# A change to a kernel

A Trainium2 kernel in raw Bass. Each change is traced through the code before it is run; then its result is given, and at the end why.

## The inputs

From the reference program:

~~~python
D_MODEL = 1024
BATCH = 1
SEQ = 256
DEPTH = 2
N_MIXERS = 4
D_FF = 2816
N_MOD = 9
EPS = 1e-6
Q_BLOCK = 128
GRID_W = 64
POOL_WINDOWS = (2, 4, 8, 16)
N_POOL = len(POOL_WINDOWS)
POOL_GROUP = D_MODEL // N_POOL
DIFF_HEADS = 8
DIFF_HEAD_DIM = D_MODEL // DIFF_HEADS // 2
DIFF_V_DIM = 2 * DIFF_HEAD_DIM
ROPE_THETA = 500000.0
ROT_DIM = DIFF_HEAD_DIM // 4
GQA_HEADS = 8
GQA_KV_HEADS = 2
GQA_HEAD_DIM = D_MODEL // GQA_HEADS
GQA_GROUP = GQA_HEADS // GQA_KV_HEADS
GQA_Q_DIM = GQA_HEADS * GQA_HEAD_DIM
GQA_KV_DIM = GQA_KV_HEADS * GQA_HEAD_DIM
AXIAL_THETA = 10000.0
AXIAL_DIM = GQA_HEAD_DIM // 2
CONV_WIDTH = 3
DEPTH_2 = 1
A_HEADS = 8
A_HEAD_DIM = 64
A_WIDTH = A_HEADS * A_HEAD_DIM
MOBA_BLOCK = 256
MOBA_TOPK = 3
MOBA_QCHUNK = 32
ROPE_THETA_2 = 10000.0
B_HEADS = 4
B_HEAD_DIM = 128
B_WIDTH = B_HEADS * B_HEAD_DIM
MLSTM_CHUNK = 64
CONV_WIDTH_2 = 4
D_FF_2 = ((8 * D_MODEL + 3 * 256 - 1) // (3 * 256)) * 256
NORM_EPS = 1e-6
IN_WIDTH = sum(IN_SIZES)
def setup_inputs(seed=0):
    out = dict(first_inputs(seed))
    for name, value in second_inputs(seed + 1).items():
        if name != "x":
            out[name + "_2"] = value
    return out
def setup_inputs(seed=0):
    import zlib
    import numpy as np
    out = dict(_drawn_inputs(seed))
    spreads = {}
    factors = {'norm_mix_g_2': 5.071,
     'b_igate_2': 200.0,
     'mlstm_norm_g_2': 23.625,
     'norm_ffn_g_2': 11.063,
     'norm_final_g_2': 21.585}
    for name, (base, spread) in spreads.items():
        noise = np.random.default_rng([zlib.crc32(name.encode()), seed]).standard_normal(out[name].shape)
        drawn = base * np.exp(spread * noise) if base else spread * noise
        out[name] = __import__('jax').numpy.asarray(drawn.astype(out[name].dtype))
    for name, factor in factors.items():
        out[name] = (out[name] * factor).astype(out[name].dtype)
    return out
~~~

## The kernel

This version passes the check below. Parts that the changes do not touch are left out, as marked.

~~~python
import math
from collections import namedtuple
from contextlib import ExitStack
import numpy as np
import concourse.bass as bass
from concourse import mybir
F32 = mybir.dt.float32
F32R = mybir.dt.float32r
ALU = mybir.AluOpType
ACT = mybir.ActivationFunctionType
AX = mybir.AxisListType
P = 128
D = 1024
S = 256
TB = S // P
KT = D // P
# ... lines 17 to 19 left out
BLK = 512
# ... lines 21 to 24 left out
NMOD = 9
MCH = 512
A, B, T, M = 4, 5, 6, 7
# ... lines 28 to 36 left out
class Nth:
    def __init__(self, first, i=None, per=0):
        self.first, self.i, self.per = first, i, per
        self.at = first if i is None else i * per + first
    def back(self, k):
        return self.first - k if self.i is None else self.i * self.per + (self.first - k)
    def lap(self, size):
# ... lines 44 to 48 left out
    def next(self, name):
        n = self.n.get(name, 0)
        self.n[name] = n + 1
        if self.i is None:
            return Nth(n)
        return Nth(n, self.i, self.per[name])
    def seen(self, name):
        n = self.n.get(name, 0)
        return n if self.i is None else self.i * self.per[name] + n
# ... lines 58 to 98 left out
def build(nc, d, out):
    ctx = ExitStack()
    def sb(name, cols, dt=F32, parts=P):
        return ctx.enter_context(nc.sbuf_tensor(name, [parts, cols], dt))
    def sem(name):
        return ctx.enter_context(nc.semaphore(name))
    with ctx:
        ps = ctx.enter_context(nc.psum_tensor("ps", [P, 8, BLK], F32))
# ... lines 107 to 116 left out
        arena = sb("arena", 9984)
        ident = sb("ident", P)
        ones = sb("ones", P)
        cols = sb("cols", 104)
        modb = sb("modb", 2 * NMOD * KT)
        modc = sb("modc", 2 * NMOD * KT)
        scol = sb("scol", KT)
# ... lines 124 to 129 stand in the diff
        xnt = xn[:, :].rearrange("p (t n) -> p t n", t=TB)
        nth = nthi[:, :].rearrange("p (k s) -> p k s", k=KT)
        ntl = ntlo[:, :].rearrange("p (k s) -> p k s", k=KT)
        hth = hthi[:, :].rearrange("p (b k s) -> p b k s", b=2, k=2)
        htl = htlo[:, :].rearrange("p (b k s) -> p b k s", b=2, k=2)
        C_NORM, C_C, C_MIX, C_FFN, C_CONV = 0, 48, 56, 64, 72
# ... lines 136 to 142 left out
        class Arena:
            def __init__(self):
                self.at = 0
            def take(self, n, parts=P):
                self.at += n
                assert self.at <= 9984, self.at
                return arena[0:parts, self.at - n:self.at]
# ... lines 150 to 155 stand in the diff
        row = arena[:, 9984 - D:9984]
        ar = Arena()
        ar.at = 4 * MCH * 2 + MCH + TB * FFW
        padded = ar.take(2 * (S + 16)).rearrange("p (k s) -> p k s", k=2)
        win = [ar.take(2 * (S + 16)).rearrange("p (k s) -> p k s", k=2) for _ in range(2)]
# ... lines 161 to 182 left out
        ar.at = rest
# ... lines 184 to 186 left out
        ar.at = rest
# ... lines 188 to 201 left out
        raw_landed = [sem(f"raw_landed{i}") for i in range(RAW)]
        w_hi, w_lo, w_used = sem("w_hi"), sem("w_lo"), sem("w_used")
        filled = {b: sem(f"filled{b}") for b in (A, B, T, M)}
        drained = {b: sem(f"drained{b}") for b in (A, B, T, M)}
        sums_done = sem("sums_done")
        sums_read = [sem("sums_read0"), sem("sums_read1")]
        silu_done = sem("silu_done")
# ... lines 209 to 220 stand in the diff
            sem("row_landed"), sem("edge_landed"), sem("attn_landed"), sem("mix_landed"), sem("late_landed"))
        consts_set, cact_ready = sem("consts_set"), sem("cact_ready")
        out_done, y_ready = sem("out_done"), sem("y_ready")
        dve_chain, pool_chain, act_chain = sem("dve_chain"), sem("pool_chain"), sem("act_chain")
        pool_diff, pool_hi, pool_lo = sem("pool_diff"), sem("pool_hi"), sem("pool_lo")
        lam_prod, lam_exp = sem("lam_prod"), sem("lam_exp")
        roped = sem("roped")
        top_ready, probs_ready, mix_ready, head_out, out_copied = (
            sem("top_ready"), sem("probs_ready"), sem("mix_ready"), sem("head_out"), sem("out_copied"))
        heads_v, heads_rstd, heads_normed = sem("heads_v"), sem("heads_rstd"), sem("heads_normed")
        conv_in, conv_sum, conv_out, conv_done = sem("conv_in"), sem("conv_sum"), sem("conv_out"), sem("conv_done")
        gated = sem("gated")
        mask_landed, attention_over = sem("mask_landed"), sem("attention_over")
        rows_step, rows_act, rows_done = sem("rows_step"), sem("rows_act"), sem("rows_done")
        hb_ready, den_abs = sem("hb_ready"), sem("den_abs")
        den_ready, decay_in, decay_out = sem("den_ready"), sem("decay_in"), sem("decay_out")
        y_done, merged = sem("y_done"), sem("merged")
        def kn(w, k0, k, c0, n):
            return w.rearrange("(k p) n -> p k n", p=P)[:, k0:k0 + k, c0:c0 + n]
        ffns = [(d["ffn_w_gu"][0, 0], d["ffn_w_down"][0, 0]), (d["ffn_w_gu"][0, 1], d["ffn_w_down"][0, 1]),
# ... lines 241 to 248 stand in the diff
        pool_pieces = [(d["pool_w"].rearrange("g (k p) n -> p (g k) n", p=P), 8)]
        qkv_pieces = pieces_of_matrix(d["diff_w_qkv"], range(0, 3 * D, BLK))
        wo_pieces = pieces_of_matrix(d["diff_w_o"], (0, BLK))
# ... lines 252 to 263 left out
        class Chain:
            def __init__(self, eng, s):
                self.eng, self.s, self.n = eng, s, 0
            def link(self, ins):
                ins.then_inc(self.s, 1)
                self.n += 1
            def wait(self):
                self.eng.wait_ge(self.s, self.n)
# ... lines 272 to 274 left out
        def _(sp):
            n = Tally()
            def free_slot(p):
                if p.i is not None or p.first >= RAW:
                    sp.wait_ge(w_hi, p.back(RAW - 2))
                    sp.wait_ge(w_lo, p.back(RAW - 2))
                s = p.first % RAW
                return raw[:, s * PIECE:(s + 1) * PIECE], raw_landed[s]
            def load_gu(w, j, k0):
                dst, landed = free_slot(n.next("piece"))
                dst = dst.rearrange("p (k g n) -> p k g n", k=4, g=2)
                src = w.rearrange("(k p) (g n) -> p k g n", p=P, g=2)
                for g in range(2):
                    sp.dma_start(dst[:, :, g, :], src[:, k0:k0 + 4, g, bass.ds(j * FFW, FFW)]).then_inc(landed, 16)
            def load_down(w, j):
                dst, landed = free_slot(n.next("piece"))
                dst = dst.rearrange("p (k n) -> p k n", k=2)
                src = w.rearrange("(j k p) n -> p k j n", p=P, k=2)
# ... lines 293 to 295 left out
            def ffn(f):
                gu, down = ffns[f]
# ... lines 298 to 306 left out
                load_down(down, STEPS - 1)
            def matrix(pieces):
                for src, k in pieces:
                    dst, landed = free_slot(n.next("piece"))
                    dst = dst.rearrange("p (k n) -> p k n", k=k)
# ... lines 312 to 317 stand in the diff
            sp.dma_start(prow[64:72, :], d["norm_ffn_g_2"].rearrange("a (k p) -> (a k) p", p=P)).then_inc(prm_landed, 16)
            sp.dma_start(prow[72:104, :], d["conv_w_2"].rearrange("a j (k p) -> (a j k) p", p=P)).then_inc(prm_landed, 16)
            for l in range(2):
                sp.dma_start(brow[l], d["mod_b"][l, :].rearrange("(k p) -> k p", p=P)).then_inc(prm_landed, 16)
            sp.dma_start(ident[:, :], d["ident"]).then_inc(ident_landed, 16)
            sp.dma_start(x, d["x"][0].rearrange("(t p) n -> p t n", p=P)).then_inc(x_landed, 16)
# ... lines 324 to 335 left out
            for t in range(TB):
                sp.wait_ge(y_ready, t + 1)
                sp.dma_start(out[0, t * P:(t + 1) * P, :], xnt[:, t, :]).then_inc(out_done, 16)
            sp.wait_ge(out_done, 16 * TB)
        @block.tensor
        def _(pe):
            n = Tally()
            def piece():
                p = n.next("piece")
                pe.wait_ge(w_lo, p.back(-2))
                s = p.first % RING
                return whi[:, s * PIECE:(s + 1) * PIECE], wlo[:, s * PIECE:(s + 1) * PIECE]
            def bank(b):
                f = n.next(b)
                if f.first:
                    pe.wait_ge(drained[b], f.at)
                return ps[:, b, :]
            def three(o, hi, lo, wh, wl, start, stop):
                pe.matmul(o, hi, wh, start=start, stop=False)
                pe.matmul(o, hi, wl, start=False, stop=False)
                return pe.matmul(o, lo, wh, start=False, stop=stop)
            def turned(t, h, first):
                pe.wait_ge(nt_lo, 4 * first + 2 * t + h + 1)
            def columns(kt, first):
                o = [None, None]
                for h in range(kt // 4):
                    wh, wl = piece()
                    wh = wh.rearrange("p (k n) -> p k n", k=4)
                    wl = wl.rearrange("p (k n) -> p k n", k=4)
                    for t in range(TB):
                        if h == 0:
                            o[t] = bank((A, B)[t])
                        if first is not None:
                            turned(t, h, first)
                        for k in range(4):
                            kk = 4 * h + k
                            mm = three(o[t], nth[:, kk, t * P:(t + 1) * P], ntl[:, kk, t * P:(t + 1) * P],
                                       wh[:, k, :], wl[:, k, :], kk == 0, kk == kt - 1)
                        if t == 0 and h == kt // 4 - 1:
                            mm.then_inc(filled[A], 1)
                    mm.then_inc(w_used, 1)
# ... lines 377 to 379 left out
            def down(par, start, stop, s=None):
                wh, wl = piece()
                wh = wh.rearrange("p (k h n) -> p k h n", k=2, h=2)
                wl = wl.rearrange("p (k h n) -> p k h n", k=2, h=2)
                for t in range(TB):
                    if start:
                        sums_free(t, s)
                    for h in range(2):
                        for k in range(2):
                            mm = three(ps[:, 2 * t + h, :], hth[:, par, k, t * P:(t + 1) * P],
                                       htl[:, par, k, t * P:(t + 1) * P], wh[:, k, h, :], wl[:, k, h, :],
                                       start and k == 0, stop and k == 1)
# ... lines 392 to 397 stand in the diff
                o = bank(T)
                for k in range(2):
                    for t in range(TB):
                        mm = pe.transpose(o[:, (2 * k + t) * P:(2 * k + t + 1) * P],
                                          sil[:, t, k * P:(k + 1) * P], ident[:, :])
                mm.then_inc(filled[T], 1)
            def sum_chunk():
                c = n.next("chunk")
                pe.wait_ge(acc_step, c.at * KT + KT)
                o = bank(M)
# ... lines 408 to 413 stand in the diff
                for h, b in enumerate((M, T)):
                    pe.matmul(bank(b), ones[:, :], xn[:, h * BLK:(h + 1) * BLK], start=True, stop=True)\
                      .then_inc(filled[b], 1)
# ... lines 417 to 440 stand in the diff
                step(1, True)
                if MOD_LOOP[f][2][0]:
                    sum_chunk()
                with pe.Fori(0, (STEPS - 3) // 2) as i:
                    n.enter(i, pe_turn(f))
                    for e in range(2):
                        step(e, False)
# ... lines 448 to 454 stand in the diff
                    gate_rows()
# ... lines 456 to 466 stand in the diff
                wl = wl.rearrange("p (k n) -> p k n", k=KT)
                s = n.next("sums").at
                for t in range(TB):
# ... lines 470 to 476 left out
                    if t == 0:
                        mm.then_inc(sums_done, 1)
                mm.then_inc(w_used, 1)
            def onto_sums(halves, first, k0=0):
                s = n.next("sums").at
                for c in range(2):
                    for h in range(halves):
                        wh, wl = piece()
                        wh = wh.rearrange("p (k n) -> p k n", k=4)
                        wl = wl.rearrange("p (k n) -> p k n", k=4)
                        for t in range(TB):
# ... lines 488 to 490 left out
                            for k in range(4):
                                kk = k0 + 4 * h + k
                                mm = three(ps[:, 2 * t + c, :], nth[:, kk, t * P:(t + 1) * P],
                                           ntl[:, kk, t * P:(t + 1) * P], wh[:, k, :], wl[:, k, :],
                                           h == 0 and k == 0, h == halves - 1 and k == 3)
                            if c == 1 and h == halves - 1 and t == 0:
                                mm.then_inc(sums_done, 1)
# ... lines 498 to 504 stand in the diff
                pe.wait_ge(drained[B], n.seen(B))
                def scores(h):
                    o = bank(T)
                    for i, c0 in enumerate((0, D)):
# ... lines 509 to 511 left out
                    mm.then_inc(filled[T], 1)
                    pe.wait_ge(drained[T], n.seen(T))
                    for c, b in enumerate((A, B)):
# ... lines 515 to 519 left out
                        mm.then_inc(filled[b], 1)
                def mix(h):
# ... lines 522 to 527 left out
                    mm.then_inc(filled[M], 1)
# ... lines 529 to 548 left out
            def second_mix():
                first = n.next("turned").at
                pe.wait_ge(mix_landed, 16 * 4)
                o = bank(M)
                for t in range(TB):
                    for k in range(KT):
# ... lines 555 to 561 stand in the diff
                    pe.wait_ge(conv_in, 2 * b + 2)
                    for t in range(TB):
                        o = bank((T, M)[t])
                        for q in range(4):
                            mm = pe.transpose(o[:, q * P:(q + 1) * P], convin[:, t, q * P:(q + 1) * P], ident[:, :])
                        mm.then_inc(filled[(T, M)[t]], 1)
# ... lines 568 to 571 left out
                for r in range(HA // 2):
# ... lines 573 to 577 left out
                    mm.then_inc(filled[T], 1)
                    pe.wait_ge(drained[T], n.seen(T))
                    for e in range(2):
# ... lines 581 to 584 left out
                        pe.matmul(o[:, P:3 * P], qkTa[rows, P:S], qkTa[rows, S:2 * S], start=True, stop=True)\
                          .then_inc(filled[A], 1)
# ... lines 587 to 590 left out
                        mm.then_inc(filled[M], 1)
# ... lines 592 to 614 left out
                for h in range(HB):
# ... lines 616 to 626 left out
                    pe.matmul(o[:, 129:258], scT[:, S:S + P], vbx[:, 1, h, :], start=False, stop=True)\
                      .then_inc(filled[B], 1)
# ... lines 629 to 632 left out
                first = n.next("turned").at
# ... lines 634 to 641 left out
            def for_b(first):
                wh, wl = piece()
                wh = wh.rearrange("p (k n) -> p k n", k=4)
                wl = wl.rearrange("p (k n) -> p k n", k=4)
                for t in range(TB):
# ... lines 647 to 651 left out
                    if t == 0:
                        mm.then_inc(filled[A], 1)
                mm.then_inc(w_used, 1)
            pe.sem_inc(w_used, 1)
            pe.wait_ge(prm_landed, 16 * 7)
            pe.wait_ge(ident_landed, 16)
            o = bank(A)
            pe.transpose(o[:, 0:NROWS], prow[0:NROWS, :], ident[0:NROWS, 0:NROWS])
# ... lines 660 to 667 stand in the diff
            pool()
            turn_join()
            ffn(1, True)
# ... lines 671 to 681 left out
        def _(act):
            n = Tally()
            own = Chain(act, act_chain)
            def make_hi():
                p = n.next("piece")
                act.wait_ge(raw_landed[p.first % RAW], p.lap(RAW) * 32 + 32)
                if p.i is not None or p.first >= RING:
                    act.wait_ge(w_used, p.back(RING - 2))
# ... lines 690 to 692 left out
            def split(k):
                for _ in range(k):
                    make_hi()
            def full(b):
                f = n.next(b)
                act.wait_ge(filled[b], (n.next("small B") if b == B else f).at + 1)
                return ps[:, b, :]
# ... lines 700 to 715 left out
            def step(par, k, ahead=3):
                steps(None, k, ahead)
                inner_hi(par)
# ... lines 719 to 731 left out
            def join(split_too=True, squared=1):
                n.next("join")
                for t in range(TB):
                    for _ in range(squared):
                        squares(t)
                    for h in range(2):
# ... lines 738 to 741 left out
                        if split_too:
                            act.wait_ge(drained[b], f.at + 1)
                            nc.scalar.activation(nth[:, 4 * h:4 * h + 4, t * P:(t + 1) * P],
                                                 xnt[:, t, h * BLK:(h + 1) * BLK].rearrange("p (k s) -> p k s", k=4),
                                                 ACT.Copy).then_inc(nt_hi, 1)
            def turned_hi():
                for t in range(TB):
                    for h in range(2):
                        o = full(((A, B), (T, M))[t][h])
                        nc.scalar.activation(nth[:, 4 * h:4 * h + 4, t * P:(t + 1) * P],
                                             o.rearrange("p (k s) -> p k s", k=4), ACT.Copy).then_inc(nt_hi, 1)
            def skip_chunks(k):
                for _ in range(k):
                    n.next(M)
# ... lines 756 to 770 left out
                    gate_rows(0.5)
            def pool():
                for g in range(4):
                    act.wait_ge(pool_diff, g + 1)
                    src = win[(g + 1) % 2][:, :, 8:8 + S]
                    nc.scalar.activation(nth[:, 2 * g:2 * g + 2, :], src, ACT.Copy).then_inc(pool_hi, 1)
                gate_rows(1.0)
                split(1)
            def diff_attention():
                for b in range(6):
                    split(2)
                    f = n.next(A)
                    act.wait_ge(filled[A], f.at + 1)
# ... lines 784 to 822 left out
            def second_mix():
# ... lines 824 to 874 left out
                act.wait_ge(filled[T], n.seen(T))
                own.link(nc.scalar.activation(va_rows[0], ps[0:4, T, S:2 * S], ACT.Abs))
                own.wait()
                own.link(nc.scalar.activation(va_rows[0], va_rows[0], ACT.Exp, scale=-1.0))
                own.wait()
# ... lines 880 to 902 left out
                for c in range(2):
                    n.next(A)
                    n.next(B)
                    split(1)
# ... lines 907 to 914 stand in the diff
            join()
            ffn(0, True)
            join(False)
# ... lines 918 to 933 left out
        def _(dve):
# ... lines 935 to 944 left out
            def split(k):
                for _ in range(k):
                    make_lo()
            def full(b):
                f = n.next(b)
                dve.wait_ge(filled[b], (n.next("small B") if b == B else f).at + 1)
                return ps[:, b, :]
            def full_with_piece(b, pieces_behind):
                n.next(b)
                dve.wait_ge(w_used, n.seen("piece") - (pieces_behind - 1))
                return ps[:, b, :]
            def add_chunk():
                c = n.next("chunk")
                for k in range(KT):
                    if k % 4 == 0:
                        dve.wait_ge(mod_landed[k // 4], c.at * 16 + 16)
                    src = mraw[k // 4][:, k % 4, :]
                    if k == 0:
                        e = v.tensor_scalar(acc, src, cact[:, 0:1], None, ALU.mult)
                    else:
                        dve.wait_ge(acc_step, c.at * KT + k)
                        e = v.scalar_tensor_tensor(acc, src, cact[:, k:k + 1], acc, ALU.mult, ALU.add)
                    e.then_inc(acc_step, 1)
            def keep_chunk(at):
# ... lines 969 to 974 stand in the diff
                for t, b in enumerate((A, B)):
                    if t == 0:
                        f = n.next(A)
# ... lines 978 to 984 left out
            def inner_lo(par):
                f = n.next(T)
                dve.wait_ge(ht_hi, n.next("inner").at + 1)
                at = slice(par * BLK, (par + 1) * BLK)
                v.tensor_tensor(htlo[:, at], ps[:, T, :], hthi[:, at].bitcast(F32), ALU.subtract)\
# ... lines 990 to 999 stand in the diff
                turns = (STEPS - 1) // 2 - (f == 4)
                with dve.Fori(0, turns) as i:
                    n.enter(i, {"piece": 6, A: 2, B: 2, T: 2, "silu": 4, "inner": 2,
                                **({M: per, "chunk": per} if per else {})})
# ... lines 1004 to 1024 left out
            def joined(t, gated, by_piece):
                s = n.next("sums 0") if t == 0 else n.next("sums 1")
                if t == 0:
                    dve.wait_ge(sums_done, s.at + 1)
                else:
                    dve.wait_ge(w_used, n.seen("piece") - (by_piece - 1))
                o = ps[:, 2 * t:2 * t + 2, :].rearrange("p b n -> p (b n)")
                if gated:
# ... lines 1033 to 1035 left out
                    v.tensor_tensor(xnt[:, t, :], o, gate[:, :], ALU.mult).then_inc(sums_read[t], 1)
# ... lines 1037 to 1039 left out
                else:
                    v.tensor_tensor(x[:, t, :], x[:, t, :], o, ALU.add).then_inc(sums_read[t], 1)
                    dve.wait_ge(sums_read[t], s.at + 1)
            def join(g_cols, shift=None, scale=None, sums=True, gated=True, by_piece=2, split_too=True,
                     final=False):
                if scale is not None:
                    own.link(v.scalar_tensor_tensor(scol[:, :], scale, 1.0, g_cols, ALU.add, ALU.mult))
                    own.wait()
                    g_cols = scol[:, :]
                for t in range(TB):
                    if sums:
                        joined(t, gated, by_piece)
                        if gated:
                            own.wait()
# ... lines 1054 to 1057 left out
                    if final:
                        r, nx = n.next("rstd"), n.next("x")
                        if t == 0:
                            dve.wait_ge(row_landed, 32)
                        dve.wait_ge(rstd_done, r.at + 1)
# ... lines 1063 to 1071 stand in the diff
                        for q in range(4):
                            k = 4 * h + q
                            e = v.tensor_scalar(xnt[:, t, k * P:(k + 1) * P], o[:, q * P:(q + 1) * P],
                                                g_cols[:, k:k + 1], None if shift is None else shift[:, k:k + 1],
                                                ALU.mult, *(() if shift is None else (ALU.add,)))
                        e.then_inc(drained[b], 1)
                    if split_too:
                        for h in range(2):
                            dve.wait_ge(nt_hi, n.next("turned half").at + 1)
                            at = nth[:, 4 * h:4 * h + 4, t * P:(t + 1) * P]
                            v.tensor_tensor(ntl[:, 4 * h:4 * h + 4, t * P:(t + 1) * P],
                                            xnt[:, t, h * BLK:(h + 1) * BLK].rearrange("p (k s) -> p k s", k=4),
                                            at.bitcast(F32), ALU.subtract).then_inc(nt_lo, 1)
            def turned_lo():
                for t in range(TB):
                    for h in range(2):
# ... lines 1088 to 1091 left out
                        dve.wait_ge(nt_hi, n.next("turned half").at + 1)
                        v.tensor_tensor(ntl[:, 4 * h:4 * h + 4, t * P:(t + 1) * P],
                                        ps[:, b, :].rearrange("p (k s) -> p k s", k=4),
                                        nth[:, 4 * h:4 * h + 4, t * P:(t + 1) * P].bitcast(F32), ALU.subtract)\
                         .then_inc(nt_lo, 1)
                        v.engine_nop().then_inc(drained[b], 1)
            def pool():
# ... lines 1099 to 1101 left out
                for g, w in enumerate(WINDOWS):
                    own.wait()
# ... lines 1104 to 1106 left out
                    own.wait()
                    src, lo, hi = padded, 1, S + 16
                    own.link(v.tensor_tensor(win[0][:, :, 1:hi], src[:, :, 0:hi - 1], src[:, :, 1:hi], ALU.add))
                    for j in range(1, g + 1):
                        m = 1 << (j - 1)
                        src, dst = win[(j - 1) % 2], win[j % 2]
                        lo, hi = lo + m, hi - m
                        own.wait()
                        own.link(v.tensor_tensor(dst[:, :, lo:hi], src[:, :, lo - m:hi - m], src[:, :, lo + m:hi + m],
                                                 ALU.add))
                    own.wait()
# ... lines 1118 to 1124 left out
                    own.wait()
                    diff = win[(g + 1) % 2][:, :, 8:8 + S]
                    v.scalar_tensor_tensor(diff, o[:, :, 8:8 + S], 1.0 / w, padded[:, :, 8:8 + S],
                                           ALU.mult, ALU.subtract).then_inc(pool_diff, 1)
                    dve.wait_ge(pool_hi, g + 1)
# ... lines 1130 to 1135 stand in the diff
                dve.wait_ge(drained[M], n.seen(M))
                dve.wait_ge(drained[T], n.seen(T))
                dve.wait_ge(row_landed, 16)
                own.link(v.tensor_tensor(gate[:, :], gate[:, :], row, ALU.mult))
                own.wait()
            def diff_attention():
# ... lines 1142 to 1150 left out
                own.wait()
# ... lines 1152 to 1155 left out
                own.wait()
                own.link(v.tensor_scalar(lam[:, 5:6], lam[:, 4:5], LAM_INIT, None, ALU.subtract))
                own.wait()
# ... lines 1159 to 1195 left out
            def second_mix():
# ... lines 1197 to 1208 left out
                for b in range(2):
# ... lines 1210 to 1220 left out
                    for q in range(4):
# ... lines 1222 to 1228 left out
                        for j in range(4):
                            tap = cols[:, C_CONV + 8 * j + k:C_CONV + 8 * j + k + 1]
                            src = pad[:, j:j + S]
# ... lines 1232 to 1344 left out
                for t in range(TB):
                    s = n.next("sums 0") if t == 0 else n.next("sums 1")
                    if t == 0:
                        dve.wait_ge(sums_done, s.at + 1)
                    else:
                        dve.wait_ge(w_used, n.seen("piece") - 1)
# ... lines 1351 to 1354 left out
                for c in range(2):
# ... lines 1356 to 1364 left out
                    own.wait()
# ... lines 1366 to 1368 left out
                own.wait()
# ... lines 1370 to 1372 left out
                split(4)
            v.engine_nop().then_inc(w_lo, 1)
            o = full(A)
            v.tensor_copy(cols[:, :], o[:, 0:NROWS]).then_inc(cols_copied, 1)
# ... lines 1377 to 1387 stand in the diff
            join(*modulated(0, 0), sums=False)
            ffn(0, True)
            join(*modulated(0, 1), split_too=False)
# ... lines 1391 to 1403 left out
            for t in range(TB):
# ... lines 1405 to 1410 left out
                dve.wait_ge(rstd_done, r.at + 1)
# ... lines 1412 to 1414 left out
        def _(pool):
# ... lines 1416 to 1418 left out
            def load_chunk(layer, chunk):
                c = n.next("chunk")
                src = d["mod_w"][layer].rearrange("(k p) n -> p k n", p=P)
                for h in range(2):
                    if c.first:
# ... lines 1424 to 1429 stand in the diff
                layer, first, pat = MOD_LOOP[f]
                per = sum(pat)
                if per:
                    with pool.Fori(0, (STEPS - 1) // 2) as i:
                        n.enter(i, {"chunk": per})
                        for k in range(per):
                            load_chunk(layer, i * per + (first + k))
                        n.leave((STEPS - 1) // 2)
            def diagonals(layer, v):
# ... lines 1439 to 1445 stand in the diff
                        pool.wait_ge(sq_done, r + 1)
                        g.tensor_scalar(ss[:, t:t + 1], ss[:, t:t + 1], 1.0 / D, EPS, ALU.mult, ALU.add)\
                         .then_inc(rstd_v, 1)
# ... lines 1449 to 1454 stand in the diff
                own.link(g.tensor_scalar(hss[:, 0:k], hss[:, 0:k], 1.0 / width, EPS, ALU.mult, ALU.add))
                own.wait()
                g.tensor_tensor(hss[:, 0:k], hss[:, 0:k], power[:, 0:1].to_broadcast([P, k]), ALU.pow)\
                 .then_inc(heads_rstd, 1)
            def rope(x1, x2, cos, sin, tmp):
                own.wait()
# ... lines 1461 to 1464 left out
                own.wait()
                g.tensor_tensor(x1, tmp[0], tmp[1], ALU.subtract)
                own.link(g.tensor_tensor(x2, tmp[2], tmp[3], ALU.add))
            def skip(k=1, **kw):
                for name, b in (("a", A), ("b", B), ("t", T), ("m", M)):
                    n.n[b] = n.n.get(b, 0) + kw.get(name, 0) * k
# ... lines 1471 to 1476 left out
            def diag_of(layer, v):
                pool.wait_ge(drained[M], n.seen(M))
                diagonals(layer, v)
                skip(t=1, m=1)
            g.memset(power[:, :], -0.5).then_inc(consts_set, 1)
# ... lines 1482 to 1489 stand in the diff
            join()
# ... lines 1491 to 1497 stand in the diff
            ffn(1)
            pool.wait_ge(nt_lo, 8)
            diag_of(0, 8)
# ... lines 1501 to 1506 left out
            pool.wait_ge(nt_lo, 12)
# ... lines 1508 to 1512 left out
            pool.wait_ge(nt_lo, 16)
            pool.wait_ge(attn_landed, 48)
            for t in range(TB):
# ... lines 1516 to 1520 left out
                own.wait()
# ... lines 1522 to 1547 left out
            pool.wait_ge(nt_lo, 28)
            pool.wait_ge(mix_landed, 64)
            for t in range(TB):
# ... lines 1551 to 1555 left out
                own.wait()
# ... lines 1557 to 1564 left out
            skip(t=1, m=1)
            skip(HB, a=1, b=1, t=1)
            pool.wait_ge(drained[B], n.seen(B))
# ... lines 1568 to 1580 stand in the diff
    build(nc, args, out)
    result = run_bass_kernel_spmd(nc, [{f"in_{name}": a for name, a in arrays.items()}], core_ids=[0])
    return result.results[0]["out"]
~~~

## The check

Each version is built for the chip and then run in the instruction-level simulator with its race detector on. The run must end, and the outputs must be finite and agree with the reference within bounds. A version can fail by a data race, a semaphore race, a deadlock, NaN or inf, wrong values, a read of memory that it has not written, or a refusal by the build. The simulator fills memory that was never written with NaN and refuses most reads of bytes that still belong to an earlier tile.

## Change 1, to the kernel above

~~~diff
--- before.py
+++ after.py
@@ -124,6 +124,7 @@
         cact = sb("cact", KT)
         ss = sb("ss", 2)
         rstd = sb("rstd", 2)
+        rdiag = sb("rdiag", TB * P)
         power = sb("power", 2)
         small = sb("small", 96)
         x = xres[:, :].rearrange("p (t n) -> p t n", t=TB)
@@ -150,6 +151,8 @@
         ar = Arena()
         mraw = [ar.take(4 * MCH).rearrange("p (k n) -> p k n", k=4) for _ in range(2)]
         acc = ar.take(MCH)
+        mfirst = mraw + [arena[:, 5504 + 4 * MCH * i:5504 + 4 * MCH * (i + 1)].rearrange("p (k n) -> p k n", k=4)
+                         for i in range(2)]
         sil = ar.take(TB * FFW).rearrange("p (t n) -> p t n", t=TB)
         prow = ar.take(P)
         brow = [ar.take(P, 72) for _ in range(2)]
@@ -209,12 +212,13 @@
         h_ready = sem("h_ready")
         ht_hi, ht_lo = sem("ht_hi"), sem("ht_lo")
         mod_landed = [sem("mod_landed0"), sem("mod_landed1")]
-        mod_read = [sem("mod_read0"), sem("mod_read1")]
+        first_landed, first_used = [sem(f"first_landed{i}") for i in range(4)], sem("first_used")
+        c_landed = sem("c_landed")
         acc_step, acc_ready, acc_used, modc_ready = sem("acc_step"), sem("acc_ready"), sem("acc_used"), sem("modc_ready")
         diag_ready, gate_ready, gate_step = sem("diag_ready"), sem("gate_ready"), sem("gate_step")
         gate_used = sem("gate_used")
         x_ready, x_step, sq_done, rstd_v, rstd_done = sem("x_ready"), sem("x_step"), sem("sq_done"), sem("rstd_v"), sem("rstd_done")
-        xn_ready, hf_ready, nt_hi, nt_lo = sem("xn_ready"), sem("hf_ready"), sem("nt_hi"), sem("nt_lo")
+        rdiag_ready, hf_ready, nt_hi, nt_lo = sem("rdiag_ready"), sem("hf_ready"), sem("nt_hi"), sem("nt_lo")
         x_landed, prm_landed, ident_landed = sem("x_landed"), sem("prm_landed"), sem("ident_landed")
         cols_copied = sem("cols_copied")
         row_landed, edge_landed, attn_landed, mix_landed, late_landed = (
@@ -241,8 +245,9 @@
                 (d["ffn_w_gu"][1, 0], d["ffn_w_down"][1, 0]), (d["ffn_w_gu"][1, 1], d["ffn_w_down"][1, 1]),
                 (d["w_gate_up_2"][0], d["w_down_2"][0])]
         MOD_FIRST = [(0, j) for j in range(4)]
-        MOD_STEP0 = [[(0, 4), (0, 5)], [(0, 16), (0, 17)], [(1, 10), (1, 11), (1, 17)], [], []]
-        MOD_LOOP = [(0, 6, (1, 1)), (1, 0, (1, 1)), (1, 12, (1, 0)), (0, 0, (0, 0)), (0, 0, (0, 0))]
+        MOD_STEP0 = [[(0, 4)], [(1, 11)], [(1, 17)], [], []]
+        MOD_LOOP = [(0, 5, (1, 1)), (1, 0, (1, 1)), (1, 12, (1, 0)), (0, 0, (0, 0)), (0, 0, (0, 0))]
+        MOD_POOL = [(0, 15), (0, 16), (0, 17), (1, 10)]
         in_blocks = [0, 512, 1024, 1536, 2048, 2560, 3072, 3592, 4104, 4616, 5128]
         def pieces_of_matrix(w, blocks, kt=KT):
             return [(kn(w, k0, 4, c0, BLK), 4) for c0 in blocks for k0 in range(0, kt, 4)]
@@ -312,6 +317,7 @@
                     for h in range(2):
                         sp.dma_start(dst[:, h * k // 2:(h + 1) * k // 2, :],
                                      src[:, h * k // 2:(h + 1) * k // 2, :]).then_inc(landed, 16)
+            sp.dma_start(cact[:, :], d["c_cols"]).then_inc(c_landed, 16)
             sp.dma_start(prow[0:48, :], d["norm_g"].rearrange("l j (k p) -> (l j k) p", p=P)).then_inc(prm_landed, 16)
             sp.dma_start(prow[48:56, :], d["c"].rearrange("a (k p) -> (a k) p", p=P)).then_inc(prm_landed, 16)
             sp.dma_start(prow[56:64, :], d["norm_mix_g_2"].rearrange("a (k p) -> (a k) p", p=P)).then_inc(prm_landed, 16)
@@ -392,6 +398,32 @@
                     if stop and t == 0:
                         mm.then_inc(sums_done, 1)
                 mm.then_inc(w_used, 1)
+            def down_piece():
+                wh, wl = piece()
+                return (wh.rearrange("p (k h n) -> p k h n", k=2, h=2),
+                        wl.rearrange("p (k h n) -> p k h n", k=2, h=2))
+            def down_block(w, par, t, stop):
+                wh, wl = w
+                for h in range(2):
+                    for k in range(2):
+                        mm = three(ps[:, 2 * t + h, :], hth[:, par, k, t * P:(t + 1) * P],
+                                   htl[:, par, k, t * P:(t + 1) * P], wh[:, k, h, :], wl[:, k, h, :],
+                                   False, stop and k == 1)
+                return mm
+            def first_columns(first):
+                w = [tuple(a.rearrange("p (k n) -> p k n", k=4) for a in piece()) for _ in range(2)]
+                for t, b in enumerate((A, B)):
+                    o = bank(b)
+                    for h in range(2):
+                        turned(t, h, first)
+                        for k in range(4):
+                            kk = 4 * h + k
+                            mm = three(o, nth[:, kk, t * P:(t + 1) * P], ntl[:, kk, t * P:(t + 1) * P],
+                                       w[h][0][:, k, :], w[h][1][:, k, :], kk == 0, kk == KT - 1)
+                        if t:
+                            mm.then_inc(w_used, 1)
+                        elif h:
+                            mm.then_inc(filled[A], 1)
             def turn_inner():
                 pe.wait_ge(drained[A], n.seen(A))
                 pe.wait_ge(drained[B], n.seen(B))
@@ -408,6 +440,15 @@
                 for q in range(MCH // P):
                     mm = pe.matmul(o[:, q:q + 1], acc[:, q * P:(q + 1) * P], ones[:, 0:1], start=True, stop=True)
                 mm.then_inc(filled[M], 1)
+            def own_chunk(h0, lap):
+                o = bank(M)
+                for h in range(2):
+                    pe.wait_ge(first_landed[h0 + h], 16 * lap)
+                    for q in range(MCH // P):
+                        for k in range(4):
+                            mm = pe.matmul(o[:, 4 * h + q:4 * h + q + 1], mfirst[h0 + h][:, k, q * P:(q + 1) * P],
+                                           cact[:, 4 * h + k:4 * h + k + 1], start=(k == 0), stop=(k == 3))
+                    mm.then_inc((first_used, filled[M])[h], 1)
             def gate_rows():
                 g = n.next("gate")
                 pe.wait_ge(diag_ready, g.at + 1)
@@ -417,24 +458,28 @@
             def turn_join():
                 j = n.next("join")
                 for t in range(TB):
-                    pe.wait_ge(xn_ready, j.at * 2 + t + 1)
+                    pe.wait_ge(rdiag_ready, j.at * 2 + t + 1)
                     for h in range(2):
-                        turn_half(xnt, t, h)
-            def turn_half(src, t, h):
+                        turn_half(x, t, h, rdiag[:, t * P:(t + 1) * P])
+            def turn_half(src, t, h, times=None):
                 b = ((A, B), (T, M))[t][h]
                 o = bank(b)
                 for q in range(4):
-                    mm = pe.transpose(o[:, q * P:(q + 1) * P], src[:, t, (4 * h + q) * P:(4 * h + q + 1) * P],
-                                      ident[:, :])
+                    tile = src[:, t, (4 * h + q) * P:(4 * h + q + 1) * P]
+                    if times is None:
+                        mm = pe.transpose(o[:, q * P:(q + 1) * P], tile, ident[:, :])
+                    else:
+                        mm = pe.matmul(o[:, q * P:(q + 1) * P], tile, times, start=True, stop=True)
                 mm.then_inc(filled[b], 1)
             def ffn(f, gated):
                 first, s = n.next("turned").at, n.next("sums").at
-                columns(KT, first)
+                first_columns(first)
                 turn_inner()
-                for _ in MOD_STEP0[f]:
-                    sum_chunk()
                 def step(par, start):
                     columns(KT, None)
+                    if start:
+                        for _ in MOD_STEP0[f]:
+                            sum_chunk()
                     pe.wait_ge(drained[T], n.seen(T))
                     down(1 - par, start, False, s)
                     turn_inner()
@@ -448,7 +493,11 @@
                         if MOD_LOOP[f][2][1 - e]:
                             sum_chunk()
                     n.leave((STEPS - 3) // 2)
-                step(0, False)
+                columns(KT, None)
+                pe.wait_ge(drained[T], n.seen(T))
+                before = down_piece()
+                down_block(before, 1, 0, False)
+                turn_inner()
                 if MOD_LOOP[f][2][1]:
                     sum_chunk()
                 if gated:
@@ -456,11 +505,16 @@
                     pe.wait_ge(drained[T], n.seen(T) - 1)
                 else:
                     pe.wait_ge(drained[T], n.seen(T))
-                down(0, False, True)
+                last = down_piece()
+                down_block(last, 0, 0, True).then_inc(sums_done, 1)
+                down_block(before, 1, 1, False).then_inc(w_used, 1)
+                down_block(last, 0, 1, True).then_inc(w_used, 1)
             def pe_turn(f):
                 k = sum(MOD_LOOP[f][2])
                 return {"piece": 6, A: 2, B: 2, T: 2, **({M: k, "chunk": k} if k else {})}
             def pool():
+                for j in range(4):
+                    own_chunk(0, 3 + j)
                 gate_rows()
                 wh, wl = piece()
                 wh = wh.rearrange("p (k n) -> p k n", k=KT)
@@ -498,7 +552,8 @@
                         mm.then_inc(w_used, 1)
             def diff_attention():
                 first = n.next("turned").at
-                for _ in range(6):
+                first_columns(first)
+                for _ in range(5):
                     columns(KT, first)
                 pe.wait_ge(roped, 2)
                 pe.wait_ge(drained[A], n.seen(A))
@@ -555,7 +610,8 @@
                         mm = pe.matmul(o[:, 8 * t:8 * t + 8], xnt[:, t, k * P:(k + 1) * P], w8[:, k, :],
                                        start=(k == 0), stop=(k == KT - 1))
                 mm.then_inc(filled[M], 1)
-                for b in range(3):
+                first_columns(first)
+                for b in range(2):
                     columns(KT, first)
                 for b in range(2):
                     columns(KT, first)
@@ -660,8 +716,9 @@
             pe.transpose(o[:, 128:200], brow[0][:, :], ident[0:72, 0:72])
             pe.transpose(o[:, 256:328], brow[1][:, :], ident[0:72, 0:72]).then_inc(filled[A], 1)
             pe.wait_ge(consts_set, 3)
-            for _ in MOD_FIRST:
-                sum_chunk()
+            pe.wait_ge(cact_ready, 1)
+            for j in range(4):
+                own_chunk(2 * (j % 2), j // 2 + 1)
             turn_join()
             ffn(0, True)
             turn_join()
@@ -907,8 +964,8 @@
                 turned_hi()
                 split(4)
             act.sem_inc(w_hi, 1)
-            act.wait_ge(cols_copied, 3)
-            nc.scalar.activation(cact[:, :], cols[:, C_C:C_C + KT], ACT.Silu).then_inc(cact_ready, 1)
+            act.wait_ge(c_landed, 16)
+            nc.scalar.activation(cact[:, :], cact[:, :], ACT.Silu).then_inc(cact_ready, 1)
             n.next(A)
             skip_chunks(len(MOD_FIRST))
             split(2)
@@ -969,6 +1026,11 @@
                 o = full(M)
                 v.tensor_tensor(modc[:, bass.ds(at, 4)], o[:, 0:4], modb[:, bass.ds(at, 4)], ALU.add)\
                  .then_inc(drained[M], 1)
+            def keep_own_chunk(at):
+                o = full(M)
+                own.link(v.tensor_tensor(modc[:, at:at + 4], o[:, 0:4], modb[:, at:at + 4], ALU.add))
+                own.wait()
+                v.tensor_tensor(modc[:, at:at + 4], o[:, 4:8], modc[:, at:at + 4], ALU.add).then_inc(drained[M], 1)
             def chunk_at(layer, chunk):
                 return layer * NMOD * KT + chunk * 4
             def inner(k, ahead=3):
@@ -990,10 +1052,11 @@
                  .then_inc(drained[T], 1)
             def ffn(f, gated):
                 split(3)
+                for _ in MOD_STEP0[f]:
+                    add_chunk()
                 inner(3)
                 inner_lo(0)
                 for l, c in MOD_STEP0[f]:
-                    add_chunk()
                     keep_chunk(chunk_at(l, c))
                 layer, first, pat = MOD_LOOP[f]
                 per = sum(pat)
@@ -1063,9 +1126,7 @@
                         v.scalar_tensor_tensor(x[:, t, :], x[:, t, :], rstd[:, t:t + 1], row, ALU.mult, ALU.mult)\
                          .then_inc(x_ready, 1)
                         dve.wait_ge(x_ready, nx.at + 1)
-                    r = n.next("rstd")
-                    dve.wait_ge(rstd_done, r.at + 1)
-                    v.tensor_scalar(xnt[:, t, :], x[:, t, :], rstd[:, t:t + 1], None, ALU.mult).then_inc(xn_ready, 1)
+                    n.next("rstd")
                     for h in range(2):
                         b = ((A, B), (T, M))[t][h]
                         o = full(b)
@@ -1130,6 +1191,7 @@
                     own.link(v.tensor_tensor(ntl[:, 2 * g:2 * g + 2, :], diff, nth[:, 2 * g:2 * g + 2, :].bitcast(F32),
                                              ALU.subtract))
                     v.engine_nop().then_inc(pool_lo, 1)
+                    keep_own_chunk(chunk_at(*MOD_POOL[g]))
                 split(1)
                 n.next(M)
                 n.next(T)
@@ -1377,11 +1439,10 @@
             v.tensor_copy(modb[:, 0:72], o[:, 128:200]).then_inc(cols_copied, 1)
             v.tensor_copy(modb[:, 72:144], o[:, 256:328]).then_inc(cols_copied, 1)
             v.engine_nop().then_inc(drained[A], 1)
-            dve.wait_ge(cact_ready, 1)
+            split(2)
+            dve.wait_ge(cols_copied, 3)
             for l, c in MOD_FIRST:
-                add_chunk()
-                keep_chunk(chunk_at(l, c))
-            split(2)
+                keep_own_chunk(chunk_at(l, c))
             def modulated(layer, j):
                 return norm_col(layer, j), mod_cols(layer, 3 * j), mod_cols(layer, 3 * j + 1)
             dve.wait_ge(drained[M], n.seen(M))
@@ -1424,6 +1485,13 @@
                         pool.wait_ge(acc_step, c.at * KT + (4 * h + 4 - KT))
                     pool.dma_start(mraw[h], src[:, 4 * h:4 * h + 4, bass.ds(chunk * MCH, MCH)])\
                         .then_inc(mod_landed[h], 16)
+            def load_own_chunk(layer, chunk, h0, used=None):
+                src = d["mod_w"][layer].rearrange("(k p) n -> p k n", p=P)
+                for h in range(2):
+                    if used is not None:
+                        pool.wait_ge((first_used, filled[M])[h], used[h])
+                    pool.dma_start(mfirst[h0 + h], src[:, 4 * h:4 * h + 4, chunk * MCH:(chunk + 1) * MCH])\
+                        .then_inc(first_landed[h0 + h], 16)
             def load_chunks(f):
                 for l, c in MOD_STEP0[f]:
                     load_chunk(l, c)
@@ -1439,7 +1507,7 @@
                 cols_ = mod_cols(layer, v)
                 g.tensor_tensor(diag, ident[:, :].unsqueeze(1).to_broadcast([P, KT, P]),
                                 cols_.unsqueeze(2).to_broadcast([P, KT, P]), ALU.mult).then_inc(diag_ready, 1)
-            def rms(times=1):
+            def rms(times=1, turn=True):
                 for t in range(TB):
                     for _ in range(times):
                         r = n.next("rstd").at
@@ -1449,6 +1517,10 @@
                         pool.wait_ge(rstd_v, r + 1)
                         g.tensor_tensor(rstd[:, t:t + 1], ss[:, t:t + 1], power[:, 0:1], ALU.pow)\
                          .then_inc(rstd_done, 1)
+                    if turn:
+                        pool.wait_ge(rstd_done, r + 1)
+                        g.tensor_scalar(rdiag[:, t * P:(t + 1) * P], ident[:, :], rstd[:, t:t + 1], None, ALU.mult)\
+                         .then_inc(rdiag_ready, 1)
             def pool_signal(s):
                 g.engine_nop().then_inc(s, 1)
             def head_rms(k, width):
@@ -1482,8 +1554,10 @@
             g.memset(ones[:, :], 1.0).then_inc(consts_set, 1)
             g.memset(small[:, :], 0.0).then_inc(consts_set, 1)
             pool.wait_ge(consts_set, 3)
-            for l, c in MOD_FIRST:
-                load_chunk(l, c)
+            for j, (l, c) in enumerate(MOD_FIRST):
+                load_own_chunk(l, c, 2 * (j % 2), None if j < 2 else (j - 1, j - 1))
+            pool.wait_ge(first_used, 4)
+            pool.wait_ge(filled[M], 4)
             skip(a=1, m=len(MOD_FIRST))
             pool.dma_start(row, broadcast(d["pool_scale"], D)).then_inc(row_landed, 16)
             pool.dma_start(edge.rearrange("p g e j -> p (g e j)"), d["edge"]).then_inc(edge_landed, 16)
@@ -1491,7 +1565,12 @@
             ffn(0)
             pool.wait_ge(nt_lo, 4)
             diag_of(0, 2)
+            pool.wait_ge(acc_step, KT * n.n["chunk"])
+            load_own_chunk(*MOD_POOL[0], 0)
             join()
+            for j in range(1, 4):
+                load_own_chunk(*MOD_POOL[j], 0, (4 + j, n.n[M] + j))
+            skip(m=4)
             pool.wait_ge(pool_lo, 4)
             diag_of(0, 5)
             join()
@@ -1568,13 +1647,14 @@
             head_rms(2 * HB, P)
             join()
             pool.dma_start(row, broadcast(d["norm_final_g_2"], D)).then_inc(row_landed, 16)
-            rms()
+            rms(turn=False)
 def kernel(**inputs):
     import concourse.bacc as bacc
     from concourse.bass_utils import run_bass_kernel_spmd
     nc = bacc.Bacc("TRN2", target_bir_lowering=False, num_devices=1)
     arrays = {name: np.ascontiguousarray(inputs[name]) for name in INPUTS}
     arrays.update(constants())
+    arrays["c_cols"] = np.ascontiguousarray(arrays["c"].reshape(KT, P).T)
     args = {name: nc.dram_tensor(f"in_{name}", a.shape, mybir.dt.from_np(a.dtype), kind="ExternalInput").ap()
             for name, a in arrays.items()}
     out = nc.dram_tensor("out", (1, S, D), F32, kind="ExternalOutput").ap()
~~~

### Trace

1. Hunks in order.
- SBUF: `rdiag` (TB*P = 256 columns, 1 KiB) is new.
- `mfirst` is the two `mraw` buffers plus arena columns 5504..7552 and 7552..9600.
- Semaphores: `mod_read`, `xn_ready` go; `first_landed[4]`, `first_used`, `c_landed`, `rdiag_ready` come.
- Tables: `MOD_STEP0` and `MOD_LOOP` shrink; `MOD_POOL` has four chunks.
- SP: `c_cols` is loaded into `cact`.
- PE: `down_piece`, `down_block`, `first_columns`, `own_chunk` (bank M); `turn_half` multiplies by `rdiag`; the ffn tail is reordered; `pool()` begins with four `own_chunk`; the start uses `own_chunk`.
- ACT: Silu runs in place on `cact` after `c_landed`.
- DVE: `keep_own_chunk`, `add_chunk` moved earlier, the `xnt` scaling removed, one `keep_own_chunk` per pool group.
- Pool: `load_own_chunk`, `rms(turn)`, `skip(m=4)`.
- Host: `arrays["c_cols"]`.

2. Arena. `mraw` is 0..4096, `acc` 4096..4608, `sil` 4608..5120 (FFW = 256), `prow` 5120..5248, `brow` 5248..5504. So `mfirst[2]` starts exactly after `brow`. `mfirst[3]` ends at 9600 and overlaps `row` (8960..9984). Is `row` loaded too early? Pool first does `pool.wait_ge(first_used, 4)` and `pool.wait_ge(filled[M], 4)`, so all four chunks have been read. Closed.

3. First chunks. j=0 and j=1 load unguarded into fresh slots 0,1 and 2,3. j=2 waits (1,1): `first_used` 1 and `filled[M]` 1 are j=0's two halves. j=3 waits (2,2), j=1's halves. PE waits `16 * lap` with laps 1,1,2,2. Each slot has one DMA in flight per count, so 16 and 32 mean landed data.

4. `cact`. The host array is c reshaped to (8,128) and transposed, the layout that `cols[:, C_C:...]` had. ACT waits `c_landed` 16, and PE waits `cact_ready`. DVE lost its `cact_ready` wait, but its first `add_chunk` follows `keep_own_chunk`, which waits for `filled[M]` from a matmul issued after PE's `cact_ready` wait. Ordered. `modb` is covered by `dve.wait_ge(cols_copied, 3)`.

5. `own_chunk` numbers. Columns 0..3 get k 0..3 and columns 4..7 get k 4..7. Each group of four is finished before the next starts, so a bank-wide clear of bits by `start` costs nothing. `keep_own_chunk` adds one half plus `modb`, waits on its own chain, then adds the other half; each add has one PSUM input. Right.

6. `rdiag`. `x` tile as stationary and diag(rstd) as moving gives x.T scaled per token, as the old scale and transpose did. Pool waits `rstd_done` before building it. DVE's `full(b)` is ordered behind PE's read, behind `rdiag_ready`, behind `rstd_done`, so dropping its own wait is harmless.

7. ffn tail. The last full step has par 0, so its down uses par 1 and the last one par 0: `down_block(before, 1, ...)` and `down_block(last, 0, ...)` match. `sums_done` follows both t=0 blocks; banks 0,1 are then complete, and PE goes on to banks 2,3. The final `w_used` follows last t=1. The `before` release now comes after the final `turn_inner`; whether ACT splits too far ahead depends on `RING` and the left-out `steps`. No fault is shown there.

8. Chunk coverage. Layer 0: 0..3, 4, 5..14, 15..17. Layer 1: 11, 0..9, 17, 12..16, and 10. All 36 appear. Chunk 15 (scale of the ffn(1) join) and 16, 17 (gate 8) are ready within `pool()`. PE's M uses in ffn(0): 1 + 1 + 8 + 1 = 11 chunks.

9. Bank M count through pool, on PE: 4 first chunks, 1 join, 11 chunks, 1 gate, 1 join = 18. Then the four `own_chunk` are fills 19..22, and `gate_rows` is fill 23. Pool engine: `(4 + j, n.n[M] + j)` gives (5,19), (6,20), (7,21), if its left-out ffn skip adds 11; `skip(m=4)` then brings it to 22. DVE: `keep_own_chunk` calls `full(M)` four times, waiting for 19..22, then `n.next(M)` for the gate. Both agree with PE.

10. Does ACT count the four? ACT tracks M too: at the start it has `skip_chunks(len(MOD_FIRST))`, each being `n.next(M)`. Its `pool()` is printed whole: four `pool_diff` waits with copies into `nth`, then `gate_rows(1.0)`, `split(1)`. No `skip_chunks` is there and no hunk adds one. Its M count therefore enters `gate_rows(1.0)` at 18, where PE stands at 22. (Its ffn skip is left out; it predates `MOD_POOL` and cannot contain it.)

11. Who drains the gate banks? DVE's pool does `n.next(M)`, `n.next(T)` and then `dve.wait_ge(drained[M], n.seen(M))`, so another engine drains them. GpSimd has no PSUM access by the Trainium skill's PSUM page, so it is ACT. The body of ACT's `gate_rows` is left out; through `full(M)` its wait is `filled[M]` >= 19.

12. Following it. ACT reaches that wait after `pool_diff` 4, hence after DVE's `keep_own_chunk` for g=2, which needed `filled[M]` 21. The wait for 19 passes at once. Bank M then holds modulation sums of chunk 2 or 3, or is being written by `own_chunk` j=3, whose matmuls wait for `drained[M]` 21 and for a DMA. Nothing orders ACT's read of bank M with PE's writes for fill 22 or for fill 23, nor with DVE's read of fill 22. The skill's PSUM page makes two engines on one bank and quadrant at once a collision.

13. Consequences. ACT's early increment of `drained[M]` can also meet PE's wait for 22 in place of DVE's, a semaphore race that comes after the read. The gate would hold wrong values. In the next `join`, `act.wait_ge(drained[b], f.at + 1)` for M is four low too, so ACT copies `xnt` for t=1, h=1 into `nth` while DVE may not have written it: a second data race, independent of the unseen `gate_rows` body.

14. Remaining places. `first_columns` holds two pieces and releases the second after t=1 h=1, so the bank B wait by `w_used` still means complete. The next `load_chunk` into `mraw` lies behind `diag_of(0, 5)`, which waits for `drained[M]` with the four chunks counted.

15. Weighing. The reuse of `mraw`, the tail reorder and `rdiag` close or show no fault. ACT's missing four M uses do not close. The first event is ACT's unordered access to bank M in the pool stage; the doubled meaning of `drained[M]` and the wrong gate follow it. The forecast is a data race, with a semaphore race as the nearest alternative.

Verdict before the run: it fails with a data race (chance of passing: 8 in 100).

### Result

The version failed with a data race.

~~~text
PsumBankConflict: PSUM bank conflict (core 0): Activation READ(ps) and the earlier PE WRITE(ps) both use PSUM bank 7, partitions 0-31, and nothing orders them: the earlier instruction is PE instruction #1157 and engine Activation is only synchronized with PE instructions through #1141.
Prior Instruction I-1652 :  PE Matmult out=[dt.float32@ps_set+3587:[[4096, 128], [1, 1]]] in=[dt.float32@cact_set+3:[[8, 128], [1, 1]], dt.float32@arena_set+1920:[[9984, 128], [1, 128]]] start_tensor_calc=False stop_tensor_calc=True tile_size=(128, 128) tile_position=(0, 0)  update:S[first_used]++1
Current Instruction I-5708 : ACT Activation wait:S[filled7]>=19 out=[dt.float32@gate_set:[[1024, 128], [1, 512]]] in=[dt.float32@ps_set+3584:[[4096, 128], [1, 512]], 0, 1, 0] func=ActivationFunctionType.Copy  update:S[drained7]++1
~~~

## Trying a fix

Step 10 found it. The message's ACT `wait:S[filled7]>=19` is the gate read, four M fills short; PE #1157, updating `first_used`, writes `ps` bank 7 inside `own_chunk`. ACT must count the four fills of `MOD_POOL` before `gate_rows(1.0)`, as Pool's `skip(m=4)` does.

~~~diff
--- before.py
+++ after.py
@@ -832,4 +832,5 @@
                     src = win[(g + 1) % 2][:, :, 8:8 + S]
                     nc.scalar.activation(nth[:, 2 * g:2 * g + 2, :], src, ACT.Copy).then_inc(pool_hi, 1)
+                skip_chunks(len(MOD_POOL))
                 gate_rows(1.0)
                 split(1)
~~~

ACT's gate read now waits for `filled[M]` 23, which PE reaches only after `drained[M]` 22 from DVE's last `keep_own_chunk`. The next join's M count moves up by four with it. DVE and Pool already count these fills, and the printed 19 confirms ACT's earlier tally. No storage or wait cycle is added. The remaining risk is a fault in a later stage, such as the reordered tail or `rdiag`, that this stop hid; it weighs little. Chance of passing: 87 in 100.

The patched version passed the check.

The pass confirms that ACT's missing count caused the stop; the patched version was not run on a chip. The patch cures the fault: the wait now names the gate's own fill, with no order beyond what that read needs. It gives up none of the change. ACT's later M waits are corrected by the same line, and the pass shows no further place to mend. `rdiag` and the ffn tail passed only together with the rest.

## Why change 1 failed

A wait on `filled[M]` orders a read only behind the fill that its engine's tally names. Before the change, the gate was the pool stage's first M fill for PE and ACT alike, so ACT's tally named it. On a chip, by the Trainium skill's PSUM page, a ScalarE read beside a TensorE write in one bank and quadrant is an error with wrong data; even without overlap, `gate` can take modulation sums.

The trace in hindsight. The forecast was right. Steps 9, 10 and 12 decided it, and they hold. One detail is false: step 1 says that `MOD_LOOP` shrinks, but the diff only moves the first chunk of its first entry from 6 to 5, and only `MOD_STEP0` gets shorter. The forecast does not rest on it.

Step 11 inferred that ACT drains the gate banks, although its `gate_rows` body is left out; the message settles that with an ACT read that updates `drained7`. Step 9 assumed the Pool skip of 11, and step 7 left `RING` open; the patched version's pass speaks against neither. The further faults of step 13, the early `drained[M]` increment and the `join` wait four low, were not seen by themselves: the run stopped before them, and the one patched line corrects the tally for both.

To carry over. When a change adds uses of a PSUM bank whose semaphore thresholds come from a separate tally on each engine, recount that bank on every engine that later waits on it, including those that do not touch the new uses.
